# A change to a kernel

A Trainium2 kernel in Tile for eight cores. Each change is traced through the code before it is run; then its result is given, and at the end why.

## The inputs

From the reference program:

~~~python
D_MODEL = 1024
BATCH = 1
SEQ = 512
DEPTH = 1
N_Q_HEADS = 16
N_KV_HEADS = 4
HEAD_DIM = 64
WINDOW = 128
ATTN_BLOCK = WINDOW
SSD_EXPAND = 2
D_INNER = SSD_EXPAND * D_MODEL
SSD_HEAD_DIM = 64
N_SSD_HEADS = D_INNER // SSD_HEAD_DIM
N_SSD_GROUPS = 4
D_STATE = 128
SSD_CONV = 4
CHUNK = 128
D_FF = 2816
FFN_CONV = 3
EPS = 1e-5
NEG = -1e30
Q_DIM = N_Q_HEADS * HEAD_DIM
KV_DIM = N_KV_HEADS * HEAD_DIM
BC_DIM = N_SSD_GROUPS * D_STATE
XBC_DIM = D_INNER + 2 * BC_DIM
IN_SPLITS = (Q_DIM, KV_DIM, KV_DIM, D_INNER, XBC_DIM, N_SSD_HEADS, D_MODEL, D_MODEL)
IN_DIM = sum(IN_SPLITS)
kernel_name = "hybrid_swa_sink_ssd_convffn"
_drawn_inputs = setup_float32
def setup_float32(seed: int = 0) -> dict:
    key = jax.random.key(0)
    ks = jax.random.split(key, 24)
    f32 = jnp.float32
    nrm = lambda k, shape, scale: jax.random.normal(k, shape, f32) * scale
    dt0 = jnp.exp(jax.random.uniform(ks[9], (DEPTH, N_SSD_HEADS), f32,
                                     jnp.log(0.001), jnp.log(0.1)))
    return {
        "x": nrm(ks[0], (BATCH, SEQ, D_MODEL), 1.0),
        "norm1_w": 1.0 + nrm(ks[1], (DEPTH, D_MODEL), 0.02),
        "w_in": nrm(ks[2], (DEPTH, D_MODEL, IN_DIM), D_MODEL ** -0.5),
        "b_gate": nrm(ks[3], (DEPTH, 2 * D_MODEL), 0.02),
        "attn_sinks": nrm(ks[4], (DEPTH, N_Q_HEADS), 0.5),
        "w_attn_o": nrm(ks[5], (DEPTH, Q_DIM, D_MODEL), Q_DIM ** -0.5),
        "ssd_conv_w": nrm(ks[6], (DEPTH, SSD_CONV, XBC_DIM), SSD_CONV ** -0.5),
        "ssd_conv_b": nrm(ks[7], (DEPTH, XBC_DIM), 0.02),
        "dt_bias": dt0 + jnp.log(-jnp.expm1(-dt0)),
        "a_log": jnp.log(jax.random.uniform(ks[10], (DEPTH, N_SSD_HEADS), f32, 1.0, 16.0)),
        "d_skip": 1.0 + nrm(ks[11], (DEPTH, N_SSD_HEADS), 0.02),
        "ssd_norm_w": 1.0 + nrm(ks[12], (DEPTH, D_INNER), 0.02),
        "w_ssd_o": nrm(ks[13], (DEPTH, D_INNER, D_MODEL), D_INNER ** -0.5),
        "w_out": nrm(ks[14], (DEPTH, D_MODEL, D_MODEL), D_MODEL ** -0.5),
        "norm2_w": 1.0 + nrm(ks[15], (DEPTH, D_MODEL), 0.02),
        "w_up": nrm(ks[16], (DEPTH, D_MODEL, 2 * D_FF), D_MODEL ** -0.5),
        "ffn_conv_w": nrm(ks[17], (DEPTH, FFN_CONV, 2 * D_FF), FFN_CONV ** -0.5),
        "ffn_conv_b": nrm(ks[18], (DEPTH, 2 * D_FF), 0.02),
        "w_down": nrm(ks[19], (DEPTH, D_FF, D_MODEL), D_FF ** -0.5),
        "final_norm_w": 1.0 + nrm(ks[20], (D_MODEL,), 0.02),
    }
def setup_float32(seed=0):
    import zlib
    import numpy as np
    out = dict(_drawn_inputs(seed))
    spreads = {}
    factors = {'norm1_w': 3.161,
     'b_gate': 8.0,
     'attn_sinks': 28.496,
     'ssd_conv_b': 3.838,
     'd_skip': 62.704,
     'ssd_norm_w': 5.556,
     'norm2_w': 4.27,
     'ffn_conv_b': 4.311,
     'final_norm_w': 8.709}
    for name, (base, spread) in spreads.items():
        noise = np.random.default_rng([zlib.crc32(name.encode()), seed]).standard_normal(out[name].shape)
        drawn = base * np.exp(spread * noise) if base else spread * noise
        out[name] = __import__('jax').numpy.asarray(drawn.astype(out[name].dtype))
    for name, factor in factors.items():
        out[name] = (out[name] * factor).astype(out[name].dtype)
    return out
def setup_inputs():
    return {k: jnp.asarray(v).astype(jnp.bfloat16) for k, v in setup_float32(0).items()}
~~~

## The kernel

This version passes the check below.

~~~python
import numpy as np
import ml_dtypes
import concourse.bass as bass
from concourse import mybir
F32 = mybir.dt.float32
BF = mybir.dt.bfloat16
I32 = mybir.dt.int32
AF = mybir.ActivationFunctionType
ALU = mybir.AluOpType
AX = mybir.AxisListType
S = 512
D = 1024
EPS = 1e-5
NEG = -1e30
QOFF, KOFF, VOFF, ZOFF, XOFF = 0, 1024, 1280, 1536, 3584
BOFF, COFF, DTOFF, GAOFF, GSOFF = 5632, 6144, 6656, 6688, 7712
DFF = 2816
FT = ((0, 128), (128, 128), (256, 96))
NP = 2
PW = S // NP
CPP = PW // 128
def input_shard_spec():
    return {}
CA, CB, CS = 768, 788, 794
TABW = 802
def _table():
    i = np.arange(128)
    t = np.zeros((8, 128, TABW), np.float64)
    t[:, :, 0:128] = np.eye(128)
    t[:, :, 128:256] = i[:, None] <= i[None, :]
    t[:, :, 256:384] = i[:, None] > i[None, :]
    t[:, :, 384:512] = 1.0
    t[:, :, 512:640] = np.where(i[None, :] > i[:, None], 0.0, NEG)
    t[:, :, 640:768] = np.where(i[None, :] <= i[:, None], 0.0, NEG)
    for c in range(8):
        tiles = [2 * c, 2 * c + 1, 16 + 4 * (c % 2) + c // 2]
        for u, tl in enumerate(tiles):
            for tap in range(4):
                t[c, tap * 24 + tl, CA + 4 * u + tap] = 1.0
            t[c, 96 + tl, CA + 16 + u] = 1.0
        t[c, c, CB] = 0.5
        t[c, 8 + c, CB + 1] = 0.5
        t[c, 16 + 2 * c, CB + 2] = 1.0
        t[c, 17 + 2 * c, CB + 3] = 1.0
        t[c, 32 + c, CB + 4] = 0.5
        for r in range(8):
            t[c, :, CS + r] = 1.0 if r // 2 == c // 2 else 0.0
    return t.astype(ml_dtypes.bfloat16)
def kernel(tc, ins, outs):
    nc = tc.nc
    pid = nc.partition_id()
    kv = pid // 2
    G = [list(range(8))]
    tab_d = nc.inline_tensor(_table(), name="own_tab")
    from contextlib import ExitStack
    with ExitStack() as es:
        sb = es.enter_context(tc.sbuf_pool(name="sb", bufs=1))
        wk = es.enter_context(tc.sbuf_pool(name="wk", bufs=2))
        ps = es.enter_context(tc.psum_pool(name="ps", bufs=3))
        es.enter_context(tc.manual_schedule())
        _n = [0]
        def T(shape, dt=BF, name=None):
            _n[0] += 1
            return sb.tile(shape, dt, name=name or f"t{_n[0]}")
        def W(shape, dt, tag, bufs=2):
            _n[0] += 1
            return wk.tile(shape, dt, name=f"w{_n[0]}", tag=tag, bufs=bufs)
        def P(tag="A"):
            _n[0] += 1
            return ps.tile([128, 512], F32, name=f"p{_n[0]}", tag=tag, bufs={"A": 3, "B": 3, "C": 2}[tag])
        w_in = ins["w_in"][0].rearrange("(k p) c -> p k c", p=128)
        x_sb = T([128, 4, 1024], name="x_sb")
        x_r = ins["x"][0].rearrange("(a p) c -> p a c", p=128)
        cst = T([128, TABW], name="cst")
        ident, low, up, ones = (cst[:, 128 * i:128 * (i + 1)] for i in range(4))
        msk = cst[:, 512:768]
        sel = cst[:, CS:CS + 8]
        wq = T([128, 8, 128], name="wq")
        wkk = T([128, 8, 2, 64], name="wkk")
        wvdt = T([128, 8, 68], name="wvdt")
        wxs = T([128, 8, 256], name="wxs")
        wbc = T([128, 8, 128], name="wbc")
        wz = T([128, 8, 256], name="wz")
        wg = T([128, 8, 2, 128], name="wg")
        xo_sb = T([128, 4, 128], name="xo_sb")
        wao = T([128, 8, 128], name="wao")
        wso = T([128, 16, 128], name="wso")
        wout = T([128, 8, 128], name="wout")
        wu = T([128, 8, 2, 352], name="wu")
        wu_r = ins["w_up"][0].rearrange("(k p) c -> p k c", p=128)
        wd = [T([m, 8, 128], name=f"wd{i}") for i, (o, m) in enumerate(FT)]
        wd_r = ins["w_down"][0].rearrange("(r q) c -> q r c", q=352)
        my = bass.ds(pid * 128, 128)
        def ld(dst, src):
            nc.sync.dma_start(out=dst, in_=src)
        def ldv(dst, src):
            nc.gpsimd.dma_start(out=dst, in_=src)
        vecN = T([8, 128], name="vecN")
        vecA = T([120, 128], name="vecA")
        vecB = T([40, 128], name="vecB")
        vecF = T([8, 352], name="vecF")
        row = T([128, 16], name="row")
        fwb = T([128, 128], name="fwb")
        ld(x_sb[:, 0, :], x_r[:, 0, :])
        ld(x_sb[:, 1, :], x_r[:, 1, :])
        ld(cst[:, 0:128], tab_d[bass.ds(pid, 1), :, 0:128].rearrange("o p r -> (o p) r"))
        ld(x_sb[:, 2, :], x_r[:, 2, :])
        ld(x_sb[:, 3, :], x_r[:, 3, :])
        ld(cst[:, 128:TABW], tab_d[bass.ds(pid, 1), :, 128:TABW].rearrange("o p r -> (o p) r"))
        ldv(vecN[:], ins["norm1_w"][0].rearrange("(k p) -> k p", p=128))
        ldv(vecA[0:96, :], ins["ssd_conv_w"][0].rearrange("t (k p) -> (t k) p", p=128))
        ldv(vecA[96:120, :], ins["ssd_conv_b"][0].rearrange("(k p) -> k p", p=128))
        ld(row[:, 0:4], ins["dt_bias"][:, bass.ds(pid * 4, 4)].broadcast_to([128, 4]))
        ld(row[:, 4:8], ins["a_log"][:, bass.ds(pid * 4, 4)].broadcast_to([128, 4]))
        ld(row[:, 8:12], ins["d_skip"][:, bass.ds(pid * 4, 4)].broadcast_to([128, 4]))
        ld(row[:, 12:14], ins["attn_sinks"][:, bass.ds(pid * 2, 2)].broadcast_to([128, 2]))
        ld(wvdt[:, :, 0:64], w_in[:, :, bass.ds(kv * 64 + VOFF, 64)])
        ld(wvdt[:, :, 64:68], w_in[:, :, bass.ds(pid * 4 + DTOFF, 4)])
        ld(wq[:], w_in[:, :, my])
        ld(wkk[:, :, 0, :], w_in[:, :, bass.ds(kv * 64 + KOFF, 64)])
        ld(wbc[:], w_in[:, :, bass.ds((pid % 2) * (COFF - BOFF) + kv * 128 + BOFF, 128)])
        ld(wxs[:], w_in[:, :, bass.ds(pid * 256 + XOFF, 256)])
        ld(wz[:], w_in[:, :, bass.ds(pid * 256 + ZOFF, 256)])
        ld(wg[:, :, 0, :], w_in[:, :, bass.ds(pid * 128 + GAOFF, 128)])
        ld(wg[:, :, 1, :], w_in[:, :, bass.ds(pid * 128 + GSOFF, 128)])
        ld(wao[:], ins["w_attn_o"][0].rearrange("(k p) c -> p k c", p=128)[:, :, my])
        ld(xo_sb[:], x_r[:, :, my])
        ld(wso[:], ins["w_ssd_o"][0].rearrange("(k p) c -> p k c", p=128)[:, :, my])
        ldv(vecF[0:6, :], ins["ffn_conv_w"][0].rearrange("t (v c) -> (t v) c", v=2)[:, bass.ds(pid * 352, 352)])
        ldv(vecF[6:8, :], ins["ffn_conv_b"].rearrange("o (v c) -> (o v) c", v=2)[:, bass.ds(pid * 352, 352)])
        ldv(vecB[0:16, :], ins["b_gate"][0].rearrange("(k p) -> k p", p=128))
        ldv(vecB[16:32, :], ins["ssd_norm_w"][0].rearrange("(k p) -> k p", p=128))
        ldv(vecB[32:40, :], ins["norm2_w"][0].rearrange("(k p) -> k p", p=128))
        ldv(fwb[:], ins["final_norm_w"][my].unsqueeze(0).broadcast_to([128, 128]))
        xnT = T([128, 8, 512], name="xnT")
        v_sb = T([128, 4, 64], name="v_sb")
        qT = T([128, 2, 512], name="qT")
        kT = T([128, 512], name="kT")
        attnT = T([128, 512], name="attnT")
        dec = T([128, 4, 4, 128], name="dec")
        Eb = T([128, 4, 4, 128], name="Eb")
        diag = T([128, 3, 4, 128], name="diag")
        dgD = T([128, 2, 128], name="dgD")
        cbuf = T([128, 3, 515], name="cbuf")
        cout = T([128, 4, 512], name="cout")
        zs = T([128, 2, 512], name="zs")
        tg = T([128, 2, 512], name="tg")
        xoT = T([128, 512], F32, name="xoT")
        xow = T([128, 512], F32, name="xow")
        n1w = T([128, 8], F32, name="n1w")
        v1 = T([128, 20], F32, name="v1")
        v1b = T([128, 5], F32, name="v1b")
        v2 = T([128, 24], F32, name="v2")
        fdg = T([128, 6, 3, 128], name="fdg")
        hT = T([128, 512], F32, name="hT")
        hTb = T([128, 512], BF, name="hTb")
        ubuf = T([128, 6, 514], name="ubuf")
        rb = T([128, 14], F32, name="rb")
        nsk = T([128, 2], F32, name="nsk")
        negA = T([128, 4], F32, name="negA")
        dtr = T([128, 4, 4], F32, name="dtr")
        dta = T([128, 4, 4], F32, name="dta")
        dt = T([128, 4, 4], F32, name="dt")
        dA = T([128, 4, 4], F32, name="dA")
        dAb = T([128, 4, 4], BF, name="dAb")
        dcy = T([128, 2, 4, 4], F32, name="dcy")
        ss1 = T([128, 4], F32, name="ss1")
        rs1 = T([128, 4], F32, name="rs1")
        dgx = T([128, 4, 128], name="dgx")
        eps_t = T([128, 1], F32, name="eps_t")
        wz0 = T([128, 512], name="wz0")
        mhalf = T([128, 4], F32, name="mhalf")
        FW = 130
        at_all = [T([128, 8, CPP * FW], name=f"at_all{i}") for i in range(NP)]
        ssq_all = [T([128, 8, CPP], F32, name=f"ssq_all{i}") for i in range(NP)]
        y_all = [T([128, 8, 2, PW], name=f"y_all{i}") for i in range(NP)]
        cm_all = [T([128, 8, PW], name=f"cm_all{i}") for i in range(NP)]
        h_all = [T([128, 8, PW], name=f"h_all{i}") for i in range(NP)]
        hsq_all = [T([128, 8, CPP], F32, name=f"hsq_all{i}") for i in range(NP)]
        g_all = [[y_all[i][:, :, 0, :], y_all[i][:, :, 1, :], cm_all[i][0:96, :, :]] for i in range(NP)]
        shared = [t for i in range(NP) for t in (at_all[i], ssq_all[i], y_all[i], cm_all[i], h_all[i], hsq_all[i])]
        nc.vector.memset(wz0[:], 0.0)
        nc.vector.memset(eps_t[:], EPS)
        nc.vector.memset(mhalf[:], -0.5)
        nc.scalar.preload_act_table_set("natural_log_exp_and_others")
        nc.gpsimd.memset(qT[:], 0.0)
        nc.gpsimd.memset(cbuf[:, :, 0:3], 0.0)
        nc.gpsimd.memset(ubuf[:, :, 0:2], 0.0)
        cc = es.enter_context(tc.collective(replica_groups=G, shared_outs=[t[:] for t in shared], sems=12 * NP + 2))
        sidx = [0]
        def ag(dst, src, pat="R p f -> S p R f"):
            s = cc.sems[sidx[0]]
            sidx[0] += 1
            inc = cc.remote_dma_broadcast_einops(dst, src, remote_sem=s, repeat=pat)
            cc.wait_inc(s, inc, acquire=[dst])
        pv1 = P("C")
        pz = P("B")
        for w in range(14):
            nc.tensor.matmul(pz[:], lhsT=wz0[:, 0:128], rhs=wz0[:], start=True, stop=True)
            if w == 10:
                nc.tensor.matmul(pv1[:, 0:8], lhsT=vecN[:], rhs=ident[0:8, 0:8], start=True, stop=True)
        def sumsq(a):
            junk = W([128, 1024], BF, "junk")
            if a % 2 == 0:
                nc.scalar.activation(junk[:], x_sb[:, a, :], AF.Square, accum_out=ss1[:, a:a + 1])
            else:
                nc.vector.scalar_tensor_tensor(junk[:], x_sb[:, a, :], 1.0, x_sb[:, a, :], op0=ALU.mult, op1=ALU.mult,
                                               accum_out=ss1[:, a:a + 1])
        def rstd1(e):
            sl = slice(2 * e, 2 * e + 2)
            nc.scalar.activation(rs1[:, sl], ss1[:, sl], AF.Ln, bias=eps_t[:, 0:1], scale=1.0 / D)
            nc.scalar.activation(rs1[:, sl], rs1[:, sl], AF.Exp, scale=-0.5)
            for a in (2 * e, 2 * e + 1):
                nc.vector.tensor_scalar(dgx[:, a, :], ident, rs1[:, a:a + 1], None, op0=ALU.mult)
        def transposes(e, mid=None):
            banks = []
            for kk in range(4):
                p = P("AB"[kk % 2])
                for q in range(2):
                    k = 2 * kk + q
                    for a in range(2):
                        nc.tensor.matmul(p[:, 256 * q + 128 * a:256 * q + 128 * a + 128],
                                         lhsT=x_sb[:, 2 * e + a, 128 * k:128 * k + 128], rhs=dgx[:, 2 * e + a, :],
                                         start=True, stop=True)
                banks.append(p)
            for n, (kk, q) in enumerate(((0, 0), (2, 0), (0, 1), (2, 1), (1, 0), (3, 0), (1, 1), (3, 1))):
                if n == 2 and mid:
                    mid()
                k = 2 * kk + q
                ps_, xs_ = banks[kk][:, 256 * q:256 * q + 256], xnT[:, k, 256 * e:256 * e + 256]
                if kk < 2:
                    nc.scalar.activation(xs_, ps_, AF.Copy, scale=n1w[:, k:k + 1])
                else:
                    nc.vector.tensor_scalar(xs_, ps_, n1w[:, k:k + 1], None, op0=ALU.mult)
        def proj(w_ap, i, tag="A"):
            p = P(tag)
            for k in range(8):
                nc.tensor.matmul(p[:, 0:PW], lhsT=w_ap(k), rhs=xnT[:, k, PW * i:PW * i + PW], start=(k == 0), stop=(k == 7))
            return p
        pvd = P("C")
        def vdt(e):
            for a in (2 * e, 2 * e + 1):
                for k in range(8):
                    nc.tensor.matmul(pvd[:, 128 * a:128 * a + 68], lhsT=xnT[:, k, 128 * a:128 * a + 128], rhs=wvdt[:, k, :],
                                     start=(k == 0), stop=(k == 7))
        def vdt2():
            pvd4 = pvd[:].rearrange("p (a c) -> p a c", a=4)
            nc.vector.tensor_tensor(dtr[:], pvd4[:, :, 64:68], rb[:, 0:4].unsqueeze(1).broadcast_to([128, 4, 4]), op=ALU.add)
            nc.vector.tensor_copy(v_sb[:], pvd4[:, :, 0:64])
            nc.scalar.activation(dta[:], dtr[:], AF.Abs)
            nc.scalar.activation(dta[:], dta[:], AF.Exp, scale=-1.0)
            nc.scalar.activation(dta[:], dta[:], AF.Ln, bias=1.0)
        def dts():
            nc.vector.scalar_tensor_tensor(dt[:], dtr[:], 0.0, dta[:], op0=ALU.max, op1=ALU.add)
            nc.vector.tensor_tensor(dA[:], dt[:], negA[:].unsqueeze(1).broadcast_to([128, 4, 4]), op=ALU.mult)
            nc.vector.tensor_copy(dAb[:], dA[:])
        def dcys():
            pds = P("C")
            dAf = dAb[:].rearrange("p c h -> p (c h)")
            nc.tensor.matmul(pds[:, 0:16], lhsT=up, rhs=dAf, start=True, stop=True)
            nc.tensor.matmul(pds[:, 16:32], lhsT=ones, rhs=dAf, start=True, stop=True)
            nc.scalar.activation(dcy[:].rearrange("p a c h -> p (a c h)"), pds[:, 0:32], AF.Exp)
        tris = {}
        def mktri(c, eng):
            tris[c] = W([128, 4, 128], BF, "tri", bufs=4)
            for h in range(4):
                eng.tensor_scalar(tris[c][:, h, :], low, dA[:, c, h:h + 1], None, op0=ALU.mult)
        def decays(c):
            p = P("BCAA"[c])
            nc.tensor.matmul(p[:], lhsT=up, rhs=tris[c][:].rearrange("p h l -> p (h l)"), start=True, stop=True)
            nc.scalar.activation(dec[:, c, :, :].rearrange("p h l -> p (h l)"), p[:], AF.Exp)
            if c > 0:
                pe = P("C")
                nc.tensor.matmul(pe[:], lhsT=ones, rhs=tris[c][:].rearrange("p h l -> p (h l)"), start=True, stop=True)
                nc.scalar.activation(Eb[:, c, :, :].rearrange("p j l -> p (j l)"), pe[:], AF.Exp)
        def qproj(i):
            cs = slice(PW * i, PW * i + PW)
            p = proj(lambda k: wq[:, k, :], i)
            for h in range(2):
                hs = slice(64 * h, 64 * h + 64)
                nc.scalar.activation(qT[hs, h, cs], p[hs, 0:PW], AF.Copy, scale=0.125)
        def kproj(i):
            cs = slice(PW * i, PW * i + PW)
            p = proj(lambda k: wkk[:, k, :, :].rearrange("p a b -> p (a b)"), i)
            nc.scalar.activation(kT[:, cs], p[:, 0:PW], AF.Copy)
        at = {}
        def scoresM(i):
            mx = W([128, CPP, 2], F32, "mx")
            scs = []
            for bl in range(CPP):
                b = i * CPP + bl
                kw = 128 if b == 0 else 256
                sc = P("B")
                scv = sc[:, 0:2 * kw].rearrange("p (h k) -> p h k", h=2)
                for h in range(2):
                    nc.tensor.matmul(scv[:, h, :], lhsT=ident, rhs=msk[:, 256 - kw:256], start=True, stop=False)
                    nc.tensor.matmul(scv[:, h, :], lhsT=qT[:, h, 128 * b:128 * b + 128],
                                     rhs=kT[:, 128 * b + 128 - kw:128 * b + 128], start=False, stop=True)
                scs.append(scv)
            at[i] = (scs, mx)
        def scoresR(i, bl):
            scs, mx = at[i][0:2]
            nc.vector.tensor_reduce(mx[:, bl, :], scs[bl], axis=AX.X, op=ALU.max)
            if bl < CPP - 1:
                return
            ngm = W([128, CPP, 2], F32, "ngm")
            sink = rb[:, 12:14].unsqueeze(1).broadcast_to([128, CPP, 2])
            nsink = nsk[:].unsqueeze(1).broadcast_to([128, CPP, 2])
            nc.vector.scalar_tensor_tensor(ngm[:], mx[:], -1.0, nsink, op0=ALU.mult, op1=ALU.min)
            sk = W([128, CPP, 2], F32, "sk")
            nc.vector.tensor_tensor(sk[:], ngm[:], sink, op=ALU.add)
            at[i] = (scs, ngm, sk)
        def exps(i):
            B = CPP
            scs, ngm, sk = at[i]
            nc.scalar.activation(sk[:], sk[:], AF.Exp)
            pr = W([128, B, 2, 256], BF, "pr")
            den = W([128, B, 2], F32, "den")
            for bl in range(B):
                kw = 128 if i * B + bl == 0 else 256
                for h in range(2):
                    nc.scalar.activation(pr[:, bl, h, 0:kw], scs[bl][:, h, :], AF.Exp, bias=ngm[:, bl, h:h + 1],
                                         accum_out=den[:, bl, h:h + 1])
            at[i] = (sk, pr, den)
        def probs(i):
            B = CPP
            sk, pr, den = at[i]
            nc.vector.tensor_tensor(den[:], den[:], sk[:], op=ALU.add)
            rden = W([128, B, 2], F32, "rden")
            nc.vector.reciprocal(rden[:], den[:])
            dgs = []
            for bl in range(B):
                dg = W([128, 2, 128], BF, "dg")
                for h in range(2):
                    nc.vector.tensor_scalar(dg[:, h, :], ident, rden[:, bl, h:h + 1], None, op0=ALU.mult)
                dgs.append(dg)
            at[i] = (pr, dgs)
        def pv(i):
            pr, dgs = at[i]
            po = P("C")
            prTs = []
            for bl in range(CPP):
                b = i * CPP + bl
                nk = 1 if b == 0 else 2
                pt = P("B")
                ptv = pt[:, 0:256 * nk].rearrange("p (h t q) -> p h t q", h=2, t=nk)
                for h in range(2):
                    for t in range(nk):
                        nc.tensor.matmul(ptv[:, h, t, :], lhsT=pr[:, bl, h, 128 * t:128 * t + 128], rhs=dgs[bl][:, h, :],
                                         start=True, stop=True)
                prT = W([128, 2, 2, 128], BF, "prT")
                if bl == 0 or i == 0:
                    nc.vector.tensor_copy(prT[:, :, 0:nk, :], ptv)
                else:
                    nc.scalar.activation(prT[:, :, 0:nk, :], ptv, AF.Copy)
                prTs.append(prT)
            return po, prTs
        def pv2(i, po, prTs):
            for bl in range(CPP):
                b = i * CPP + bl
                nk = 1 if b == 0 else 2
                for h in range(2):
                    for t in range(nk):
                        nc.tensor.matmul(po[64 * h:64 * h + 64, 128 * bl:128 * bl + 128], lhsT=v_sb[:, b + 1 - nk + t, :],
                                         rhs=prTs[bl][:, h, t, :], start=(t == 0), stop=(t == nk - 1))
            nc.scalar.activation(attnT[:, PW * i:PW * i + PW], po[:, 0:PW], AF.Copy)
            ag(at_all[i][:, :, 0:PW], attnT[:, PW * i:PW * i + PW])
        def tabN():
            nc.vector.tensor_copy(n1w[:], pv1[:, 0:8])
        def tab1():
            nc.tensor.matmul(pv1[:, 8:28], lhsT=vecA[:], rhs=cst[0:120, CA:CA + 20], start=True, stop=True)
            nc.vector.tensor_copy(v1[:], pv1[:, 8:28])
        def tab1b():
            nc.vector.tensor_copy(rb[:], row[:, 0:14])
            nc.vector.tensor_scalar(nsk[:], row[:, 12:14], -1.0, None, op0=ALU.mult)
            expA = W([128, 4], F32, "expA")
            nc.scalar.activation(expA[:], rb[:, 4:8], AF.Exp)
            nc.vector.tensor_scalar(negA[:], expA[:], -1.0, None, op0=ALU.mult)
            nc.vector.tensor_copy(wkk[:, :, 1, :], wkk[:, :, 0, :])
        def mkdiag(t, eng):
            for u in range(4):
                eng.tensor_scalar(diag[:, t, u, :], ident, v1[:, 4 * t + u:4 * t + u + 1], None, op0=ALU.mult)
        def mkD():
            for j in range(2):
                for e in range(2):
                    nc.vector.tensor_scalar(dgD[64 * e:64 * e + 64, j, :], ident[64 * e:64 * e + 64, :],
                                            rb[64 * e:64 * e + 64, 8 + 2 * j + e:9 + 2 * j + e], None, op0=ALU.mult)
        pv2s = []
        def tab2():
            p = P("C")
            for f, (o, m) in enumerate(FT):
                nc.tensor.matmul(p[0:m, 8 * f:8 * f + 8], lhsT=vecF[:, o:o + m], rhs=ident[0:8, 0:8], start=True, stop=True)
            nc.tensor.matmul(p[:, 24:29], lhsT=vecB[:], rhs=cst[0:40, CB:CB + 5], start=True, stop=True)
            pv2s.append(p)
        def tab2b():
            p = pv2s[0]
            for f, (o, m) in enumerate(FT):
                nc.vector.tensor_copy(v2[0:m, 8 * f:8 * f + 8], p[0:m, 8 * f:8 * f + 8])
            nc.vector.tensor_copy(v1b[:], p[:, 24:29])
        def mkfdg():
            for f, (o, m) in enumerate(FT):
                for v in range(2):
                    for u in range(3):
                        cc_ = 8 * f + 2 * u + v
                        nc.gpsimd.tensor_scalar(fdg[0:m, 3 * v + f, u, 0:m], ident[0:m, 0:m], v2[0:m, cc_:cc_ + 1], None, op0=ALU.mult)
        def tabx():
            p = P("C")
            for a in range(4):
                nc.tensor.matmul(p[:, 128 * a:128 * a + 128], lhsT=xo_sb[:, a, :], rhs=ident, start=True, stop=True)
            nc.vector.tensor_copy(xoT[:], p[:])
            nc.vector.tensor_scalar(xow[:], xoT[:], v1b[:, 4:5], 2.0, op0=ALU.mult, op1=ALU.mult)
        wts = [lambda k: wxs[:, k, 0:128], lambda k: wxs[:, k, 128:256], lambda k: wbc[:, k, :]]
        def cproj(t, i, act=False):
            p = proj(wts[t], i)
            if act:
                nc.scalar.activation(cbuf[:, t, 3 + PW * i:3 + PW * i + PW], p[:, 0:PW], AF.Copy)
            else:
                nc.vector.tensor_copy(cbuf[:, t, 3 + PW * i:3 + PW * i + PW], p[:, 0:PW])
        def conv(t, i):
            pc = P()
            for u in range(4):
                nc.tensor.matmul(pc[:, 0:PW], lhsT=diag[:, t, u, :], rhs=cbuf[:, t, PW * i + u:PW * i + u + PW],
                                 start=(u == 0), stop=(u == 3))
            if t == 2:
                bc = W([128, PW], BF, "bc")
                nc.scalar.activation(bc[:], pc[:, 0:PW], AF.Silu, bias=v1[:, 18:19])
                ag(y_all[i][:, :, 0, :], bc[:])
            else:
                nc.scalar.activation(cout[:, t, PW * i:PW * i + PW], pc[:, 0:PW], AF.Silu, bias=v1[:, 16 + t:17 + t])
        def bcin(i):
            nc.vector.tensor_copy(cout[:, 2:4, PW * i:PW * i + PW], y_all[i][:, bass.ds(kv * 2, 2), 0, :])
        def zproj(j, i):
            p = proj(lambda k: wz[:, k, 128 * j:128 * j + 128], i)
            nc.scalar.activation(zs[:, j, PW * i:PW * i + PW], p[:, 0:PW], AF.Silu)
        def gate(j, i, tag="A"):
            p = proj(lambda k: wg[:, k, j, :], i, tag)
            nc.scalar.activation(tg[:, j, PW * i:PW * i + PW], p[:, 0:PW], AF.Tanh, scale=0.5, bias=v1b[:, j:j + 1])
        def rsqrt(v, n, dt_=BF):
            y = W([128, n], dt_, f"ny{dt_}")
            nc.gpsimd.tensor_tensor(y[:], v[:], mhalf[:, 0:n], op=ALU.pow)
            return y
        def rbm(rs, n):
            p = P("C")
            for c in range(n):
                nc.tensor.matmul(p[:, 128 * c:128 * c + 128], lhsT=rs[:, c:c + 1].broadcast_to([128, 128]), rhs=ident,
                                 start=True, stop=True)
            return p
        st8 = {}
        prevb, prevf = {}, {}
        def ssdA1(i):
            c0 = i * CPP
            nb = min(CPP, 3 - c0)
            p = P("B")
            for cl in range(CPP):
                cs = slice(128 * (c0 + cl), 128 * (c0 + cl) + 128)
                nc.tensor.matmul(p[:, 128 * cl:128 * cl + 128], lhsT=cout[:, 2, cs], rhs=cout[:, 3, cs], start=True, stop=True)
                if cl < nb:
                    nc.tensor.matmul(p[:, 256 + 128 * cl:384 + 128 * cl], lhsT=cout[:, 2, cs], rhs=ident, start=True, stop=True)
            cbm = W([128, CPP, 128], BF, "cbm")
            nc.vector.tensor_tensor(cbm[:], p[:, 0:256].rearrange("p (c l) -> p c l", c=CPP),
                                    low.unsqueeze(1).broadcast_to([128, CPP, 128]), op=ALU.mult)
            Bs = W([128, CPP, 128], BF, "Bs")
            nc.scalar.activation(Bs[:, 0:nb, :], p[:, 256:256 + 128 * nb].rearrange("p (c l) -> p c l", c=nb), AF.Copy)
            M = W([128, CPP, 4, 128], BF, "M", bufs=1)
            for cl in range(CPP):
                nc.vector.tensor_tensor(M[:, cl, :, :], dec[:, c0 + cl, :, :],
                                        cbm[:, cl, :].unsqueeze(1).broadcast_to([128, 4, 128]), op=ALU.mult)
            st8[i] = [Bs, M]
        def ssdA2(i):
            c0 = i * CPP
            nb = min(CPP, 3 - c0)
            p = P("B")
            for cl in range(CPP):
                for j in range(2):
                    nc.tensor.matmul(p[:, 256 * cl + 128 * j:256 * cl + 128 * j + 128],
                                     lhsT=cout[:, j, 128 * (c0 + cl):128 * (c0 + cl) + 128], rhs=ident, start=True, stop=True)
            xc = W([128, CPP, 4, 64], BF, "xc")
            nc.vector.tensor_tensor(xc[:], p[:].rearrange("p (c h e) -> p c h e", c=CPP, h=4),
                                    dt[:, c0:c0 + CPP, :].unsqueeze(3).broadcast_to([128, CPP, 4, 64]), op=ALU.mult)
            xcd = W([128, CPP, 4, 64], BF, "xcd")
            nc.vector.tensor_tensor(xcd[:, 0:nb], xc[:, 0:nb], dcy[:, 0, c0:c0 + nb, :].unsqueeze(3).broadcast_to([128, nb, 4, 64]),
                                    op=ALU.mult)
            st8[i] += [xc, xcd]
        def ssdB(i):
            py = P("A")
            pyv = py[:].rearrange("p (j l) -> p j l", j=2)
            for j in range(2):
                nc.tensor.matmul(pyv[:, j, :], lhsT=dgD[:, j, :], rhs=cout[:, j, PW * i:PW * i + PW], start=(j == 0), stop=False)
            for cl in range(CPP):
                c = i * CPP + cl
                ls = slice(128 * cl, 128 * cl + 128)
                Bs, M, xc, xcd = (t[:, cl] for t in st8[i])
                if c < 3:
                    pst = P("B")
                    nc.tensor.matmul(pst[:, 0:256], lhsT=Bs, rhs=xcd.rearrange("p h e -> p (h e)"), start=True, stop=True)
                    pn = W([128, 256], F32, "pn")
                    pb = W([128, 256], BF, "pb")
                    if c == 0:
                        nc.vector.tensor_copy(pb[:], pst[:, 0:256])
                        nc.scalar.activation(pn[:], pst[:, 0:256], AF.Copy)
                    else:
                        nc.vector.tensor_tensor(pn[:].rearrange("p (h e) -> p h e", h=4),
                                                prevf[c - 1][:].rearrange("p (h e) -> p h e", h=4),
                                                dcy[:, 1, c, :].unsqueeze(2).broadcast_to([128, 4, 64]), op=ALU.mult)
                        nc.vector.tensor_tensor(pb[:], pn[:], pst[:, 0:256], op=ALU.add)
                        if c < 2:
                            nc.vector.tensor_tensor(pn[:], pn[:], pst[:, 0:256], op=ALU.add)
                    prevf[c], prevb[c] = pn, pb
                for h in range(4):
                    j, e = divmod(h, 2)
                    nc.tensor.matmul(pyv[64 * e:64 * e + 64, j, ls], lhsT=xc[:, h, :], rhs=M[:, h, :],
                                     start=False, stop=False)
            return pyv
        def ssdB2(i, pyv):
            for cl in range(CPP):
                c = i * CPP + cl
                if c == 0:
                    continue
                ls = slice(128 * cl, 128 * cl + 128)
                CE = ces[c]
                for h in range(4):
                    j, e = divmod(h, 2)
                    nc.tensor.matmul(pyv[64 * e:64 * e + 64, j, ls], lhsT=prevb[c - 1][:, 64 * h:64 * h + 64], rhs=CE[:, h, :],
                                     start=False, stop=(cl == CPP - 1 and h >= 2))
        ces = {}
        def mkCE(i):
            for c in range(i * CPP, i * CPP + CPP):
                if c > 0:
                    ces[c] = W([128, 4, 128], BF, "CE")
                    nc.vector.tensor_tensor(ces[c][:], Eb[:, c, :, :],
                                            cout[:, 3, 128 * c:128 * c + 128].unsqueeze(1).broadcast_to([128, 4, 128]), op=ALU.mult)
        def ssdC(i, pyv):
            y = W([128, 2, PW], BF, "y")
            nc.vector.tensor_tensor(y[:], pyv, zs[:, :, PW * i:PW * i + PW], op=ALU.mult)
            sq = W([128, 2, PW], BF, "sq")
            nc.scalar.activation(sq[:], y[:], AF.Square)
            return y, sq
        def ssdD(i, y, sq):
            pss = P("C")
            for cl in range(CPP):
                for j in range(2):
                    nc.tensor.matmul(pss[:, cl:cl + 1], lhsT=sq[:, j, 128 * cl:128 * cl + 128], rhs=ones[:, 0:1],
                                     start=(j == 0), stop=(j == 1))
            ssq = W([128, CPP], F32, "ssq")
            nc.vector.tensor_scalar(ssq[:], pss[:, 0:CPP], 1.0 / 512, EPS / 2, op0=ALU.mult, op1=ALU.add)
            ag(ssq_all[i][:], ssq[:])
        def ssq_in(i):
            v = W([128, CPP], F32, "v0")
            nc.vector.tensor_reduce(v[:], ssq_all[i][:, bass.ds(kv * 2, 2), :].rearrange("p r c -> p c r"), axis=AX.X, op=ALU.add)
            return rsqrt(v, CPP)
        def hsq_in(i):
            v = W([128, CPP], F32, "vh")
            nc.vector.tensor_reduce(v[:], hsq_all[i][:].rearrange("p r c -> p c r"), axis=AX.X, op=ALU.add)
            return rsqrt(v, CPP)
        def ynorm(i, y, pR):
            yn = W([128, 2, PW], BF, "yn")
            for j in range(2):
                nc.vector.scalar_tensor_tensor(yn[:, j, :], y[:, j, :], v1b[:, 2 + j:3 + j], pR[:, 0:PW], op0=ALU.mult, op1=ALU.mult)
                ag(y_all[i][:, :, j, :], yn[:, j, :])
        c1s, c2s = {}, {}
        def mixA(i):
            cs = slice(PW * i, PW * i + PW)
            pa = P("C")
            for k in range(8):
                nc.tensor.matmul(pa[:, 0:PW], lhsT=wao[:, k, :], rhs=at_all[i][:, k, 0:PW], start=(k == 0), stop=(k == 7))
            c1s[i] = W([128, PW], F32, "c1")
            nc.vector.scalar_tensor_tensor(c1s[i][:], tg[:, 0, cs], 1.0, pa[:, 0:PW], op0=ALU.add, op1=ALU.mult)
        def mixB(i, mid=None, at_k=4):
            pss = P("C")
            for k in range(16):
                if k == at_k and mid:
                    mid()
                j, r = divmod(k, 8)
                nc.tensor.matmul(pss[:, 0:PW], lhsT=wso[:, 2 * r + j, :], rhs=y_all[i][:, r, j, :], start=(k == 0), stop=(k == 15))
            return pss
        def mixB2(i, pss):
            cs = slice(PW * i, PW * i + PW)
            c2s[i] = W([128, PW], F32, "c2")
            nc.vector.scalar_tensor_tensor(c2s[i][:], tg[:, 1, cs], 1.0, pss[:, 0:PW], op0=ALU.add, op1=ALU.mult)
        def mixS(i):
            cm = W([128, PW], BF, "cm")
            nc.vector.tensor_tensor(cm[:], c1s[i][:], c2s[i][:], op=ALU.add)
            ag(cm_all[i][:], cm[:])
        def mixC(i):
            cs = slice(PW * i, PW * i + PW)
            pm = P("C")
            for k in range(8):
                nc.tensor.matmul(pm[:, 0:PW], lhsT=wout[:, k, :], rhs=cm_all[i][:, k, :], start=(k == 0), stop=(k == 7))
            hw = W([128, PW], BF, "hw")
            nc.vector.scalar_tensor_tensor(hw[:], pm[:, 0:PW], v1b[:, 4:5], xow[:, cs], op0=ALU.mult, op1=ALU.add)
            ag(h_all[i][:], hw[:])
            nc.vector.scalar_tensor_tensor(hT[:, cs], pm[:, 0:PW], 0.5, xoT[:, cs], op0=ALU.mult, op1=ALU.add)
            sq = W([128, PW], BF, "hsq")
            nc.scalar.activation(sq[:], hT[:, cs], AF.Square)
            hsqs[i] = sq
            nc.vector.tensor_copy(hTb[:, cs], hT[:, cs])
        hsqs = {}
        def mixD(i):
            sq = hsqs[i]
            ph = P("C")
            for cl in range(CPP):
                nc.tensor.matmul(ph[:, cl:cl + 1], lhsT=sq[:, 128 * cl:128 * cl + 128], rhs=ones[:, 0:1], start=True, stop=True)
            hs = W([128, CPP], F32, "hs")
            nc.vector.tensor_scalar(hs[:], ph[:, 0:CPP], 1.0 / D, EPS / 8, op0=ALU.mult, op1=ALU.add)
            ag(hsq_all[i][:], hs[:])
        Rs = {}
        def ffnR(i, pR):
            Rs[i] = W([128, PW], F32, "R")
            nc.scalar.activation(Rs[i][:], pR, AF.Copy)
        def upm(f, v, i, tag="A"):
            o, m = FT[f]
            p = P(tag)
            for k in range(8):
                nc.tensor.matmul(p[0:m, 0:PW], lhsT=wu[:, k, v, o:o + m], rhs=h_all[i][:, k, :], start=(k == 0), stop=(k == 7))
            return p
        def upe(f, v, i, p):
            o, m = FT[f]
            nc.vector.tensor_tensor(ubuf[0:m, 3 * v + f, 2 + PW * i:2 + PW * i + PW], p[0:m, 0:PW], Rs[i][0:m, :], op=ALU.mult)
        def up_(f, v, i, tag="A"):
            upe(f, v, i, upm(f, v, i, tag))
        def fcm(f, v, i, tag="B"):
            o, m = FT[f]
            pc = P(tag)
            for u in range(3):
                nc.tensor.matmul(pc[0:m, 0:PW], lhsT=fdg[0:m, 3 * v + f, u, 0:m],
                                 rhs=ubuf[0:m, 3 * v + f, PW * i + u:PW * i + u + PW], start=(u == 0), stop=(u == 2))
            return pc
        def fsg(f, i):
            o, m = FT[f]
            pg = fcm(f, 1, i)
            sg = W([128, PW], BF, "sg")
            nc.scalar.activation(sg[0:m, :], pg[0:m, 0:PW], AF.Silu, bias=v2[0:m, 8 * f + 7:8 * f + 8])
            return sg
        def fconv(f, i, send=True, sg=None):
            return fconvB(f, i, *fconvA(f, i, sg), send=send)
        def fconvA(f, i, sg=None):
            sg = sg or fsg(f, i)
            return sg, fcm(f, 0, i, "C")
        def fconvB(f, i, sg, pc, send=True):
            o, m = FT[f]
            gg = W([128, PW], BF, "gg", bufs=4)
            nc.vector.scalar_tensor_tensor(gg[0:m, :], pc[0:m, 0:PW], v2[0:m, 8 * f + 6:8 * f + 7], sg[0:m, :],
                                           op0=ALU.add, op1=ALU.mult)
            if send:
                ag(g_all[i][f], gg[0:m, :])
            return gg[0:m, :]
        def taps(f, v, i):
            o, m = FT[f]
            col = lambda u: v2[0:m, 8 * f + 2 * u + v:8 * f + 2 * u + v + 1]
            src = lambda u: ubuf[0:m, 3 * v + f, PW * i + u:PW * i + u + PW]
            t = W([128, PW], F32, "taps", bufs=4)
            nc.scalar.activation(t[0:m, :], src(0), AF.Identity, bias=col(3), scale=col(0))
            for u in (1, 2):
                nc.vector.scalar_tensor_tensor(t[0:m, :], src(u), col(u), t[0:m, :], op0=ALU.mult, op1=ALU.add)
            return t
        def fconvV(f, i, ts=None):
            o, m = FT[f]
            t1, t0 = ts or (taps(f, 1, i), taps(f, 0, i))
            sg = W([128, PW], BF, "sg")
            nc.scalar.activation(sg[0:m, :], t1[0:m, :], AF.Silu)
            gg = W([128, PW], BF, "gg", bufs=4)
            nc.vector.tensor_tensor(gg[0:m, :], t0[0:m, :], sg[0:m, :], op=ALU.mult)
            ag(g_all[i][f], gg[0:m, :])
        def down1(c, fs_, p=None):
            i, cl = divmod(c, CPP)
            if p is None:
                p = P("B")
                nc.tensor.matmul(p[:, 0:128], lhsT=hTb[:, 128 * c:128 * c + 128], rhs=ident, start=True, stop=False)
            for f in fs_:
                for r in range(8):
                    nc.tensor.matmul(p[:, 0:128], lhsT=g_all[i][f][:, r, 128 * cl:128 * cl + 128], rhs=wd[f][:, r, :],
                                     start=False, stop=(f == 2 and r == 7))
            return p
        def down2(c, p):
            i, cl = divmod(c, CPP)
            fin = W([128, FW], BF, "fin")
            jk = W([128, 128], BF, "jk")
            fs = W([128, 1], F32, "fs")
            nc.scalar.activation(jk[:], p[:, 0:128], AF.Square, accum_out=fs[:])
            nc.vector.tensor_tensor(fin[:, 0:128], p[:, 0:128], fwb[:], op=ALU.mult)
            nc.vector.tensor_copy(fin[:, 128:129], fs[:])
            nc.vector.tensor_tensor(fin[:, 129:130], fs[:], fin[:, 128:129], op=ALU.subtract)
            ag(f_all(c), fin[:])
        def f_all(c):
            i, cl = divmod(c, CPP)
            return at_all[i][:, :, FW * cl:FW * cl + FW]
        def outp(c, eng):
            fa = f_all(c)
            st = W([128, 1], F32, "st1")
            nc.vector.tensor_reduce(st[:], fa[:, :, 128:130], axis=AX.XY, op=ALU.add)
            if c < CPP:
                nc.vector.tensor_scalar(st[:], st[:], 1.0 / D, EPS, op0=ALU.mult, op1=ALU.add)
                rs = rsqrt(st, 1, F32)
            else:
                rs = W([128, 1], F32, "rso")
                nc.scalar.activation(rs[:], st[:], AF.Ln, bias=eps_t[:, 0:1], scale=1.0 / D)
                nc.scalar.activation(rs[:], rs[:], AF.Exp, scale=-0.5)
            ot = xnT[:, 2 * c:2 * c + 2, :].rearrange("p a (r f) -> p (a r) f", f=128)
            nc.vector.tensor_scalar(ot, fa[:, :, 0:128], rs[:, 0:1], None, op0=ALU.mult)
            eng.dma_start(out=outs[0][0][128 * c:128 * c + 128, :], in_=ot.rearrange("p r f -> p (r f)"))
        pool, vec = nc.gpsimd, nc.vector
        sumsq(0)
        sumsq(1)
        tabN()
        rstd1(0)
        sumsq(2)
        sumsq(3)
        transposes(0, lambda: rstd1(1))
        tab1()
        mkdiag(2, pool)
        mkdiag(0, pool)
        transposes(1)
        vdt(0)
        tab1b()
        tab2()
        qproj(0)
        vdt(1)
        vdt2()
        tab2b()
        kproj(0)
        dts()
        mktri(2, pool)
        mkdiag(1, pool)
        mktri(0, vec)
        mktri(1, vec)
        cproj(2, 0)
        dcys()
        decays(0)
        scoresM(0)
        for bl in range(CPP):
            scoresR(0, bl)
        decays(1)
        mktri(3, vec)
        exps(0)
        decays(2)
        cproj(0, 0)
        decays(3)
        conv(2, 0)
        probs(0)
        cproj(1, 0)
        pool.memset(wout[:, 0, 0:1], 0.0)
        ld(wout[:], ins["w_out"][0].rearrange("(k p) c -> p k c", p=128)[:, :, my])
        ld(wu[:, :, 0, :], wu_r[:, :, bass.ds(pid * 352, 352)])
        ld(wu[:, :, 1, :], wu_r[:, :, bass.ds(pid * 352 + DFF, 352)])
        mkfdg()
        a0 = pv(0)
        zproj(0, 0)
        pv2(0, *a0)
        conv(0, 0)
        mkD()
        zproj(1, 0)
        conv(1, 0)
        bcin(0)
        cproj(2, 1, act=True)
        ssdA1(0)
        mkCE(0)
        conv(2, 1)
        ssdA2(0)
        cproj(0, 1, act=True)
        py0 = ssdB(0)
        cproj(1, 1, act=True)
        ssdB2(0, py0)
        y0 = ssdC(0, py0)
        conv(0, 1)
        zproj(0, 1)
        ssdD(0, *y0)
        bcin(1)
        rs0 = ssq_in(0)
        conv(1, 1)
        tabx()
        zproj(1, 1)
        gate(0, 0)
        ynorm(0, y0[0], rbm(rs0, CPP))
        gate(1, 0)
        for t in wd:
            pool.memset(t[:, 0, 0:1], 0.0)
        for i, (o, m) in enumerate(FT):
            ld(wd[i][:], wd_r[o:o + m, :, my])
        ssdA1(1)
        ssdA2(1)
        mkCE(1)
        qproj(1)
        mixA(0)
        py1 = ssdB(1)
        kproj(1)
        ssdB2(1, py1)
        y1 = ssdC(1, py1)
        scoresM(1)
        scoresR(1, 0)
        def mid0():
            ssdD(1, *y1)
            scoresR(1, 1)
        pm0 = mixB(0, mid0)
        exps(1)
        rs1_ = ssq_in(1)
        mixB2(0, pm0)
        mixS(0)
        gate(0, 1)
        ynorm(1, y1[0], rbm(rs1_, CPP))
        probs(1)
        gate(1, 1)
        a1 = pv(1)
        pv2(1, *a1)
        nc.scalar.preload_act_table_set("silu_and_others")
        mixC(0)
        pm1 = mixB(1, lambda: mixD(0), 8)
        rh0 = hsq_in(0)
        mixB2(1, pm1)
        mixA(1)
        mixS(1)
        u0 = upm(0, 0, 0)
        ffnR(0, rbm(rh0, CPP)[:, 0:PW])
        u1 = upm(0, 1, 0)
        upe(0, 0, 0, u0)
        upe(0, 1, 0, u1)
        u2 = upm(1, 0, 0)
        u3 = upm(1, 1, 0, "B")
        ts = taps(0, 1, 0), taps(0, 0, 0)
        mixC(1)
        u4 = upm(2, 0, 0)
        upe(1, 0, 0, u2)
        mixD(1)
        upe(1, 1, 0, u3)
        fconvV(0, 0, ts)
        u5 = upm(2, 1, 0)
        upe(2, 0, 0, u4)
        fc = fconvA(1, 0)
        upe(2, 1, 0, u5)
        u1 = upm(0, 1, 1)
        t1 = taps(2, 1, 0)
        rh1 = hsq_in(1)
        fconvB(1, 0, *fc)
        t0 = taps(2, 0, 0)
        u0 = upm(0, 0, 1)
        ffnR(1, rbm(rh1, CPP)[:, 0:PW])
        u2 = upm(1, 1, 1)
        upe(0, 1, 1, u1)
        upe(0, 0, 1, u0)
        fconvV(2, 0, (t1, t0))
        d0 = down1(0, (0,))
        d1 = down1(1, (0,))
        u3 = upm(1, 0, 1)
        upe(1, 1, 1, u2)
        fconvV(0, 1)
        upe(1, 0, 1, u3)
        d0 = down1(0, (1,), d0)
        d1 = down1(1, (1,), d1)
        fconv(1, 1)
        d0 = down1(0, (2,), d0)
        down2(0, d0)
        up_(2, 1, 1)
        d1 = down1(1, (2,), d1)
        u2 = upm(2, 0, 1)
        down2(1, d1)
        sg = fsg(2, 1)
        upe(2, 0, 1, u2)
        fconv(2, 1, sg=sg)
        nc.scalar.preload_act_table_set("natural_log_exp_and_others")
        d2 = down1(2, (0,))
        d3 = down1(3, (0,))
        d2 = down1(2, (1,), d2)
        d3 = down1(3, (1,), d3)
        outp(0, nc.sync)
        outp(1, nc.sync)
        down2(2, down1(2, (2,), d2))
        down2(3, down1(3, (2,), d3))
        outp(2, nc.sync)
        outp(3, nc.scalar)
~~~

## The check

Each version is built for the chip and then run in the instruction-level simulator with its race detector on. The run must end, and the outputs must be finite and agree with the reference within bounds. A version can fail by a data race, a semaphore race, a deadlock, NaN or inf, wrong values, a read of memory that it has not written, or a refusal by the build. The simulator fills memory that was never written with NaN and refuses most reads of bytes that still belong to an earlier tile. Tile gives a tile its slot at its first write; tiles of one tag take their slots in the order in which the code first writes them, while other ready work may be reordered; a deadlock over slots is found when the kernel is built.

## Change 1, to the kernel above

~~~diff
--- before.py
+++ after.py
@@ -399,7 +399,7 @@
             nc.vector.tensor_copy(v1b[:], p[:, 24:29])
         def mkfdg():
             for f, (o, m) in enumerate(FT):
-                for v in range(2):
+                for v in range(2 if f else 0):
                     for u in range(3):
                         cc_ = 8 * f + 2 * u + v
                         nc.gpsimd.tensor_scalar(fdg[0:m, 3 * v + f, u, 0:m], ident[0:m, 0:m], v2[0:m, cc_:cc_ + 1], None, op0=ALU.mult)
@@ -638,7 +638,7 @@
             return sg, fcm(f, 0, i, "C")
         def fconvB(f, i, sg, pc, send=True):
             o, m = FT[f]
-            gg = W([128, PW], BF, "gg", bufs=4)
+            gg = W([128, PW], BF, "gg", bufs=6)
             nc.vector.scalar_tensor_tensor(gg[0:m, :], pc[0:m, 0:PW], v2[0:m, 8 * f + 6:8 * f + 7], sg[0:m, :],
                                            op0=ALU.add, op1=ALU.mult)
             if send:
@@ -658,7 +658,7 @@
             t1, t0 = ts or (taps(f, 1, i), taps(f, 0, i))
             sg = W([128, PW], BF, "sg")
             nc.scalar.activation(sg[0:m, :], t1[0:m, :], AF.Silu)
-            gg = W([128, PW], BF, "gg", bufs=4)
+            gg = W([128, PW], BF, "gg", bufs=6)
             nc.vector.tensor_tensor(gg[0:m, :], t0[0:m, :], sg[0:m, :], op=ALU.mult)
             ag(g_all[i][f], gg[0:m, :])
         def down1(c, fs_, p=None):
@@ -673,31 +673,33 @@
             return p
         def down2(c, p):
             i, cl = divmod(c, CPP)
-            fin = W([128, FW], BF, "fin")
+            fin = W([128, FW], BF, "fin", bufs=4)
             jk = W([128, 128], BF, "jk")
-            fs = W([128, 1], F32, "fs")
-            nc.scalar.activation(jk[:], p[:, 0:128], AF.Square, accum_out=fs[:])
             nc.vector.tensor_tensor(fin[:, 0:128], p[:, 0:128], fwb[:], op=ALU.mult)
-            nc.vector.tensor_copy(fin[:, 128:129], fs[:])
-            nc.vector.tensor_tensor(fin[:, 129:130], fs[:], fin[:, 128:129], op=ALU.subtract)
+            nc.scalar.activation(jk[:], p[:, 0:128], AF.Square, accum_out=fin[:, 128:130].bitcast(F32))
             ag(f_all(c), fin[:])
         def f_all(c):
             i, cl = divmod(c, CPP)
             return at_all[i][:, :, FW * cl:FW * cl + FW]
-        def outp(c, eng):
+        def outr(c):
             fa = f_all(c)
-            st = W([128, 1], F32, "st1")
-            nc.vector.tensor_reduce(st[:], fa[:, :, 128:130], axis=AX.XY, op=ALU.add)
+            st = W([128, 1], F32, "st1", bufs=4)
+            nc.vector.tensor_reduce(st[:], fa[:, :, 128:130].bitcast(F32), axis=AX.XY, op=ALU.add)
             if c < CPP:
                 nc.vector.tensor_scalar(st[:], st[:], 1.0 / D, EPS, op0=ALU.mult, op1=ALU.add)
-                rs = rsqrt(st, 1, F32)
-            else:
-                rs = W([128, 1], F32, "rso")
-                nc.scalar.activation(rs[:], st[:], AF.Ln, bias=eps_t[:, 0:1], scale=1.0 / D)
-                nc.scalar.activation(rs[:], rs[:], AF.Exp, scale=-0.5)
-            ot = xnT[:, 2 * c:2 * c + 2, :].rearrange("p a (r f) -> p (a r) f", f=128)
-            nc.vector.tensor_scalar(ot, fa[:, :, 0:128], rs[:, 0:1], None, op0=ALU.mult)
-            eng.dma_start(out=outs[0][0][128 * c:128 * c + 128, :], in_=ot.rearrange("p r f -> p (r f)"))
+                return rsqrt(st, 1, F32)
+            rs = W([128, 1], F32, "rso")
+            nc.scalar.activation(rs[:], st[:], AF.Ln, bias=eps_t[:, 0:1], scale=1.0 / D)
+            nc.scalar.activation(rs[:], rs[:], AF.Exp, scale=-0.5)
+            return rs
+        def outw(c, rs, *engs):
+            fa = f_all(c)
+            n = 8 // len(engs)
+            for e, eng in enumerate(engs):
+                ot = xnT[:, 2 * c:2 * c + 2, :].rearrange("p a (r f) -> p (a r) f", f=128)[:, n * e:n * e + n, :]
+                nc.vector.tensor_scalar(ot, fa[:, n * e:n * e + n, 0:128], rs[:, 0:1], None, op0=ALU.mult)
+                eng.dma_start(out=outs[0][0][128 * c:128 * c + 128, 128 * n * e:128 * n * (e + 1)],
+                              in_=ot.rearrange("p r f -> p (r f)"))
         pool, vec = nc.gpsimd, nc.vector
         sumsq(0)
         sumsq(1)
@@ -845,24 +847,27 @@
         upe(1, 0, 1, u3)
         d0 = down1(0, (1,), d0)
         d1 = down1(1, (1,), d1)
-        fconv(1, 1)
+        u4 = upm(2, 1, 1)
+        fconvV(1, 1)
         d0 = down1(0, (2,), d0)
         down2(0, d0)
-        up_(2, 1, 1)
-        d1 = down1(1, (2,), d1)
-        u2 = upm(2, 0, 1)
-        down2(1, d1)
+        u5 = upm(2, 0, 1)
+        upe(2, 1, 1, u4)
         sg = fsg(2, 1)
-        upe(2, 0, 1, u2)
+        d2 = down1(2, (0,))
+        upe(2, 0, 1, u5)
         fconv(2, 1, sg=sg)
         nc.scalar.preload_act_table_set("natural_log_exp_and_others")
-        d2 = down1(2, (0,))
+        d1 = down1(1, (2,), d1)
+        down2(1, d1)
         d3 = down1(3, (0,))
+        rs = outr(0)
+        outw(0, rs, nc.sync)
         d2 = down1(2, (1,), d2)
         d3 = down1(3, (1,), d3)
-        outp(0, nc.sync)
-        outp(1, nc.sync)
+        rs1_ = outr(1)
         down2(2, down1(2, (2,), d2))
         down2(3, down1(3, (2,), d3))
-        outp(2, nc.sync)
-        outp(3, nc.scalar)
+        outw(1, rs1_, nc.sync)
+        outw(2, outr(2), nc.sync)
+        outw(3, outr(3), nc.sync, nc.scalar)
~~~

### Trace

1. The diff, hunk by hunk.
 - `mkfdg`: `range(2 if f else 0)` skips f=0, so `fdg` rows 0 and 3 are not written.
 - `fconvB`, `fconvV`: tag `gg` goes from 4 to 6 slots.
 - `down2`: `fin` gets 4 slots, `fs` is gone, the DVE product comes first, and `accum_out` goes to `fin[:, 128:130].bitcast(F32)`.
 - `outp` becomes `outr` (reduce of the bitcast view, `st1` at 4 slots) and `outw` (scale and store, possibly split).
 - The tail: `fconvV(1, 1)` replaces `fconv(1, 1)`; `u4`, `u5`, `d2`, `down2(1)` and the output calls move. PSUM tags A, B, C and the order of `ag` semaphores are touched.

2. Are `fdg` rows 0 and 3 still read? Only `fcm` reads `fdg`, at `3 * v + f`. Its remaining calls come through `fconvA(1, 0)`, `fsg(2, 1)` and `fconv(2, 1, sg=sg)`: f is 1, 2, 2. For f=0 both calls are `fconvV(0, 0, ts)` and `fconvV(0, 1)`, which use `taps`. Rows 1, 4, 2, 5 are still built. The unwritten rows have no reader.

3. Space. The `sb` tiles add up to about 155,670 bytes per partition (largest: `y_all` 16384, `wu` 11264, `at_all` 8320, then `x_sb`, `xnT`, `cm_all`, `h_all` at 8192). The large `wk` tags after the change: `junk`, `tri`, `pr`, `taps` 4096 each = 16384; `gg` 3072; `fin` 1040; `jk` 512; fifteen at 2048 (`prT M xc xcd pn CE y sq yn c1 c2 R` are twelve of them) need a recount. Twelve at 2048 = 24576; `dg bc cbm Bs pb cm hw hsq sg` nine at 1024 = 9216. Sum 16384+3072+1040+512+24576+9216 = 54800, so the "fifteen" is corrected to twelve. Small tags add about 300. The total is about 210,770 bytes; rounding each small tile up to 32 bytes gives roughly 211,800. The Trainium skill's SBUF page gives 224 KiB less a 16 KiB descriptor scratch, 212,992 bytes. It fits by little over 1 KiB, with growth of about 1.6 KiB. A further reservation by the builder is not shown.

4. The bitcast operands. `fin` is 130 bf16 = 260 bytes; columns 128:130 start at byte 256, a multiple of 4, and make one fp32. In `at_all[i]` a row is 260 elements; for cl=1 the start is 130+128 = 258 elements, byte 516, and the r step is 520 bytes, both multiples of 4. The view `[128, 8, 2]` becomes `[128, 8, 1]` fp32 with step 130. The reduce over XY gives `[128, 1]`, the sum of eight cores' fp32 sums. The earlier high and residual pair summed to the same quantity, so the values agree.

5. Who writes bytes 256:260 of `fin` before `ag`? The ACT accumulator output writes all four; the DVE product writes 0:128. Both precede `ag(f_all(c), fin[:])` and both are accesses of one tile, so the broadcast depends on both. The two PSUM readers of `p` on ACT and DVE share a bank, which collides if concurrent; Tile orders same-bank pairs of engines, whichever is first.

6. Does the raw fp32 pass through a bf16 view harmfully? The broadcast carries `fin` as bf16, source and destination both bf16, so no cast alters bytes. The low half of an fp32 can look like a bf16 NaN in about one of 256 words. No compute instruction reads those halves as bf16: `outw` reads `fa[..., 0:128]` and `outr` reads fp32. A finiteness test on the DMA payload itself would object, but no printed line shows one.

7. New `taps(1, v, 1)`. `col(u)` is `v2` column `8 + 2u + v`, bias at u=3, columns 14 and 15; `tab2b` writes 8:16 for f=1. `ubuf` row 3v+1, columns 256..513: 256 and 257 come from `upe(1, v, 0)`, the rest from `upe(1, 1, 1, u2)` and `upe(1, 0, 1, u3)`, both earlier. Tag `taps` has 4 slots; tiles 7 and 8 take over t1 and t0 of `fconvV(2, 0)`, already consumed. `sg` order stays sequential: the tile two before `fsg(2, 1)` belongs to `fconvV(0, 1)`, already consumed.

8. PSUM slots in the tail. Tag B: d0, d1 are held, `pg` in `fsg(2, 1)` takes the third. d2 then needs d0's slot or `pg`'s; `down2(0)` and the Silu both stand earlier. d3 needs one more: `down2(1)` is coded before `d3 = down1(3, (0,))`, so with d1 or `pg` released there is a slot. At the end only d2 and d3 are live. Tag A: u4 and u5 use two of 3. Tag C: one `fcm(2, 0)`. No circular wait over slots.
 d2 starts its group with the `hTb` matmul in its own bank, so other groups' starts do not clear its bits.

9. Order of the f=2 work: `upe(2, 1, 1, u4)` precedes `fsg(2, 1)`, which reads row 5; `upe(2, 0, 1, u5)` precedes `fconv(2, 1, sg=sg)`, which reads row 2. Both readers have their writers.

10. Cross-core waits. Calls of `ag`: per half, bc, attn, ssq, two yn, cm, h, hsq, three g, two f, that is 13; twice gives 26 = `12 * NP + 2`. Each semaphore is used once. The new order g(1,1), f0, g(2,1), f1, f2, f3 is the same on every core. d2's PE wait is for g(0,1), sent earlier in program order; `outr(0)` and `outr(1)` wait for f0 and f1, sent earlier; f2 and f3 need g(0,1), g(1,1) and g(2,1). No core waits for something a peer sends only after that wait.

11. Remote overwrites. f1 lands in `at_all[0]`, read by `mixA(0)`; its sender has received g of half 0 from every core, which follows cm from that `mixA(0)`. g(1,1) lands in `y_all[1][:, :, 1, :]`, read by `mixB(1)`; its sender needed h of half 1 from all, downstream of it. f2 and f3 follow likewise from `mixA(1)`.

12. Output side. `ny` fp32 has 2 slots for two tiles, `rs` and `rs1_`. `rso` has 2 for c=2, 3. `outw(3, ..., nc.sync, nc.scalar)` gives n=4: columns 0:512 and 512:1024, disjoint, each read from its own `xnT` half. The last readers of `xnT` are the `gate(1, 1)` matmuls, earlier and tracked. The table preload comes after the last Silu; later ACT work is Square, Ln, Exp and stores.

13. Forecast: no step led to a failure. The riskiest new access is the fp32 word inside the bf16 `fin` and `at_all`, closed by the 256-byte offset and by `outr` reading it back as `bitcast(F32)`; the remaining doubts are a payload finiteness test and the narrow space margin.

Verdict before the run: it passes the check (chance of passing: 68 in 100).

### Result

The version produced NaN or inf.

~~~text
concourse.bass_interp.WorkerFailure: Worker process crashed during simulation: 2 (exit code 1), 3 (exit code 1), 4 (exit code 1), 6 (exit code 1)
Worker 2 raised bass_rust.NonfiniteError: w265_1316 has 1 nan elements, 0.006009615384615385%
(The other workers' errors are in this exception's `raised`, and on stderr.)
~~~

## Trying a fix

Step 6 names it: `w265_1316` reports 1 of 128 × 130 = 16640 elements, 0.006009615%, so it is `fin`, read as bf16 by `ag(f_all(c), fin[:])`. Sending both sides as fp32 keeps the bytes and hides no real NaN in the sum.

~~~diff
--- before.py
+++ after.py
@@ -678,5 +678,5 @@
             nc.vector.tensor_tensor(fin[:, 0:128], p[:, 0:128], fwb[:], op=ALU.mult)
             nc.scalar.activation(jk[:], p[:, 0:128], AF.Square, accum_out=fin[:, 128:130].bitcast(F32))
-            ag(f_all(c), fin[:])
+            ag(f_all(c).bitcast(F32), fin[:].bitcast(F32))
         def f_all(c):
             i, cl = divmod(c, CPP)
~~~

As fp32 the payload is 65 words: 64 pairs whose exponents come from their finite odd bf16 columns, and the true sum. None can be a false NaN. The 260-byte rows, 516-byte start and 520-byte step stay aligned, and no space or count changes. The new risk is whether the broadcast and `acquire=[dst]` accept a bitcast view of the shared `at_all`; the narrow space margin already got through the build. Chance of passing: 80 in 100.

The patched version passed the check.

The run confirms that the fp32 views of `fin` and `at_all` are accepted and that the outputs pass; the patched version was not run on a chip. The same 260 bytes travel, so the patch only quiets the check. It keeps the whole change and gives up one thing: a NaN in an even bf16 column would pass the payload test, though `outw` still reads that column as bf16. No other printed send carries packed fp32.

## Why change 1 failed

The finiteness test judges an operand under the dtype of its view; the two runs bear this out, since only the views of the broadcast changed between them. The low half of an fp32 word is effectively arbitrary bits: 254 of 65,536 patterns are a bf16 NaN, about one in 258. Before the change, the word travelled as a rounded bf16 and a bf16 residual, both finite.

On a chip only the checker objects: source and destination are both bf16, so the broadcast converts nothing, and `outr` reads the word back as fp32.

The trace in hindsight. Step 6 went wrong. It found the bit pattern, "about one of 256 words", then closed on absence: "A finiteness test on the DMA payload itself would object, but no printed line shows one." The check that was printed fails a version for NaN or inf. With that, step 6's own rate should have been multiplied: 128 partitions × 4 chunks × 8 cores is 4,096 words, about 16 expected NaN patterns, so under a payload test a failure was nearly certain. Step 6 did say that the broadcast carries `fin` as bf16, but it treated only a cast or a compute read of those halves as harmful. Step 13 then ranked this as a residual doubt.

Step 4 says that the old pair summed to "the same quantity"; the bf16 residual was itself rounded, so it agreed only closely. The bitcast alignment that step 4 works out holds for the fp32 word. The patched send views the whole 260-byte row as fp32, so its start in a row of `at_all` is byte 0 or 260, not the 516 that the fix cites; both are multiples of 4. The 26 collectives of step 10 recount correctly. The runs showed no second fault.

To carry over. When an fp32 value is stored through a bitcast in a bf16 tile that is then broadcast or otherwise read as bf16, check whether the simulator tests the halves as bf16, and multiply the NaN rate of about 1 in 258 per low half by the number of words sent.
